# A change to a kernel

A Trainium2 kernel in raw Bass. Each change is traced through the code before it is run; then its result is given, and at the end why.

## The inputs

From the reference program:

~~~python
D_MODEL = 2048
BATCH = 1
SEQ = 256
DEPTH = 1
N_HEADS = 16
QK_NOPE_DIM = 128
QK_ROPE_DIM = 64
QK_HEAD_DIM = QK_NOPE_DIM + QK_ROPE_DIM
V_HEAD_DIM = 128
Q_LORA_RANK = 512
KV_LORA_RANK = 512
ROPE_THETA = 10000.0
Q_BLOCK = 128
POOL_WINDOWS = (2, 4, 8, 16)
POOL_GROUPS = 4
POOL_GROUP_DIM = D_MODEL // 8
POOL_WIDTH = POOL_GROUPS * POOL_GROUP_DIM
N_BRANCHES = 2
D_FF = (8 * D_MODEL + 3 * 256 - 1) // (3 * 256) * 256
EPS = 1e-6
IN_SPLITS = (Q_LORA_RANK, KV_LORA_RANK, QK_ROPE_DIM, POOL_WIDTH, N_BRANCHES * D_MODEL)
D_IN = sum(IN_SPLITS)
CHUNK = 64
SB_HEADS = 8
SB_HEAD_DIM = 128
SB_WIDTH = SB_HEADS * SB_HEAD_DIM
SGU_GROUPS = 8
SGU_GROUP_DIM = 128
SGU_WIDTH = SGU_GROUPS * SGU_GROUP_DIM
SGU_LEN = 128
D_FF_2 = 4 * D_MODEL
IN_COLS = 3 * SB_WIDTH + 2 * SGU_WIDTH + 2 * D_MODEL
_drawn_inputs = setup_inputs
def setup_inputs(seed=0):
    out = dict(first_inputs(seed))
    for name, value in second_inputs(seed + 1).items():
        if name != "x":
            out[name + "_2"] = value
    return out
def setup_inputs(seed=0):
    import zlib
    import numpy as np
    out = dict(_drawn_inputs(seed))
    spreads = {}
    factors = {'attn_norm_g': 4.413,
     'b_gate': 8.0,
     'q_a_norm_g': 8.0,
     'kv_a_norm_g': 8.0,
     'q_norm_g': 8.0,
     'k_norm_g': 8.0,
     'pool_scale': 14.532,
     'ffn_norm_g': 12.816,
     'g_q_2': 200.0,
     'g_k_2': 200.0,
     'sgu_ln_g_2': 38.384,
     'sgu_ln_b_2': 200.0,
     'b_spatial_2': 31.616,
     'g_mix_2': 5.24,
     'g_ff_2': 8.0}
    for name, (base, spread) in spreads.items():
        noise = np.random.default_rng([zlib.crc32(name.encode()), seed]).standard_normal(out[name].shape)
        drawn = base * np.exp(spread * noise) if base else spread * noise
        out[name] = __import__('jax').numpy.asarray(drawn.astype(out[name].dtype))
    for name, factor in factors.items():
        out[name] = (out[name] * factor).astype(out[name].dtype)
    return out
~~~

## The kernel

This version passes the check below. Parts that the changes do not touch are left out, as marked.

~~~python
import numpy as np
import concourse.bass as bass
from concourse import mybir
F32 = mybir.dt.float32
F32R = mybir.dt.float32r
I32 = mybir.dt.int32
ALU = mybir.AluOpType
ACT = mybir.ActivationFunctionType
AX = mybir.AxisListType
P = 128
TOK = 2
S = TOK * P
D = 2048
KC = D // P
N = 512
EPS = 1e-6
Q_RANK, KV_RANK, ROPE, POOL = 512, 512, 64, 1024
NOPE, VDIM, HEADS = 128, 128, 16
QK = NOPE + ROPE
# ... lines 20 to 24 left out
COL_POOL = COL_KR + ROPE
COL_GATE = COL_POOL + POOL
PAIRS = HEADS // 2
# ... lines 28 to 104 left out
    def pair(self, p):
        return (self.panel0 + p) % 2
def two_blocks(nc, x, positions, attn_norm_g, w_in, b_gate, q_a_norm_g, w_q_b, kv_a_norm_g, w_kv_b,
# ... lines 108 to 118 left out
    xres = place("xres", [P, TOK, D])
# ... lines 120 to 140 left out
    k_rope = place("k_rope", [P, 2, S])
# ... lines 142 to 146 left out
    def part(start, *shape):
        size = int(np.prod(shape))
        ap = arena[:, start:start + size]
        if len(shape) == 2:
            return ap.rearrange("p (a b) -> p a b", a=shape[0])
        if len(shape) == 3:
            return ap.rearrange("p (a b c) -> p a b c", a=shape[0], b=shape[1])
        return ap
# ... lines 155 to 160 left out
    q_rows = part(0, TOK, 2, QK)
    k_rows = part(768, TOK, 2, QK)
    v_rows = part(1536, TOK, 2, VDIM)
# ... lines 164 to 175 stand in the diff
    gain_k = part(5312, QK)
    bias = part(5504, N)
# ... lines 178 to 228 left out
    pairs = [nc.alloc_psum_tensor(f"pair{i}", [P, TOK, N], F32) for i in range(2)]
    aux = nc.alloc_psum_tensor("aux", [P, 4, N], F32)
    third = aux[:, 2:4, :]
    tail_bank = [pairs[1][:, 0, :], pairs[1][:, 1, :], aux[:, 0, :]]
    sem = nc.alloc_semaphore
# ... lines 234 to 237 left out
    evac_done = sem("evac_done")
# ... lines 239 to 255 left out
    lhs_hi_ready = sem("lhs_hi_ready")
    lhs_ready = sem("lhs_ready")
# ... lines 258 to 270 left out
    gate_out = sem("gate_out")
    q_sq = sem("q_sq")
# ... lines 273 to 278 stand in the diff
    exp_done = sem("exp_done")
    p_ready = sem("p_ready")
    p_turned = sem("p_turned")
    p_copied = sem("p_copied")
    av_done = sem("av_done")
    av_stored = sem("av_stored")
# ... lines 285 to 290 left out
    moving = sem("moving")
# ... lines 292 to 316 left out
    def token_rows(ap):
        return ap.rearrange("(t p) n -> p t n", p=P)
    block = nc.Block()
    with block:
        @block.sync
        def _(sp):
            def load(at, p, w, col, row0=0, groups=None):
                kch, n = at.panels[p]
                for g in range(kch // 4) if groups is None else groups:
                    k = 2 * g
                    sp.wait_ge(lo_ready, at.gran(p, k) + 2)
                    rows = w[bass.ds(row0 + g * 4 * P, 4 * P), bass.ds(col, n)]
                    sp.dma_start(raw[:, at.raw_slot(p, k), :, 0:n],
                                 rows.rearrange("(c p) n -> p c n", p=P)
                                 ).then_inc(raw_loaded[at.raw_slot(p, k)], 16)
            def move_half(n):
                sp.wait_ge(row_flipped, n + 1)
                r, f, kq = BLOCKS[n - 2]
                sp.wait_ge(lhs_ready, 8 * f + 2 * kq + 2)
# ... lines 336 to 341 left out
            for b in range(4):
                blk = slice(b * N, (b + 1) * N)
                if b == 0:
                    sp.dma_start(xres[:, 0, blk], x[0, 0:P, blk]).then_inc(x_first, 16)
                    sp.dma_start(xres[:, 1, blk], x[0, P:S, blk]).then_inc(x_loaded[0], 16)
                else:
                    sp.dma_start(xres[:, :, blk], token_rows(x[0])[:, :, blk]).then_inc(x_loaded[b], 16)
                if b < 2:
                    rows = w1[b * 4 * P:(b + 1) * 4 * P, COL_POOL:COL_POOL + N].rearrange("(c p) n -> p c n", p=P)
                    sp.dma_start(raw[:, b, 0:2, :], rows[:, 0:2]).then_inc(raw_first[b], 16)
                    sp.dma_start(raw[:, b, 2:4, :], rows[:, 2:4]).then_inc(raw_loaded[b], 16)
                else:
                    load(at, 0, w1, COL_POOL, groups=[b])
            for p, col in enumerate((COL_POOL + N, COL_KR, 0, COL_KV)):
                load(at, p + 1, w1, col)
            with sp.Fori(0, 2) as i:
                for p in range(2):
                    load(At("pool", i), p, w_pool_o[0], i * (2 * N) + p * N)
            def sub(at, p, u):
# ... lines 361 to 378 stand in the diff
            move_half(3)
            load(at, 1, w_out[0], N, groups=[1, 2, 3])
            for p in range(2, 4):
                load(at, p, w_out[0], p * N)
            at = At("ffn_first")
            load(at, 0, w_ffn_gate[0], 0)
# ... lines 385 to 434 left out
            last = At("ffn2_last")
            for j in range(3):
                sp.wait_ge(evac_done, last.panel(5 + j) + 1 + EVAC_CREDIT)
                sp.dma_start(token_rows(out[0])[:, :, j * N:(j + 1) * N],
                             xres[:, :, j * N:(j + 1) * N]).then_inc(out_done, 16)
            for n, (t, c0, c1) in enumerate(TAIL):
                sp.wait_ge(tail_rows, n + 1)
                sp.dma_start(out[0, t * P:(t + 1) * P, c0:c1], xres[:, t, c0:c1]).then_inc(out_done, 16)
            sp.wait_ge(out_done, (3 + len(TAIL)) * 16)
        @block.gpsimd
        def _(pool):
# ... lines 446 to 468 left out
            nc.gpsimd.memset(mix[:, :, D:2 * D], 1.0).then_inc(mix_ones, 1)
            to_all(bias, b_gate[0, 0:N], "bias")
# ... lines 471 to 476 stand in the diff
                    pool.wait_ge(moved_taken, b)
                pool.sem_inc(moving, 1)
# ... lines 479 to 482 left out
            def move_rows(n):
                pool.wait_ge(row_flipped, n + 1)
                if n >= 2:
                    r, f, kq = BLOCKS[n - 2]
                    pool.wait_ge(lhs_ready, 8 * f + 2 * kq + 2)
# ... lines 488 to 519 left out
        def _(act):
            def hi(at, p, k0, k1, after_panel=None):
                for k in range(k0, k1):
                    width = at.panels[p][1] if after_panel is None else after_panel
                    act.wait_ge(raw_loaded[at.raw_slot(p, k)], at.loads(p, k))
                    act.wait_ge(gran_used, at.gran(p, k) + 1)
                    h = (at.gran0 + at.starts[p] + k) % 2
                    nc.scalar.activation(w_hi[:, at.slot(p, k), :, 0:width],
                                         raw[:, at.raw_slot(p, k), 2 * h:2 * h + 2, 0:width],
                                         ACT.Copy).then_inc(hi_ready, 1)
# ... lines 530 to 534 left out
            def squares_of(b, at=None, p=None):
                if at is not None:
                    act.wait_ge(evac_done, at.panel(p) + 1 + EVAC_CREDIT)
# ... lines 538 to 541 left out
                if b == 3:
                    act.sem_inc(sumsq, 1)
# ... lines 544 to 548 left out
            def first_half(b):
                act.wait_ge(raw_first[b], 16)
                act.wait_ge(gran_used, at.gran(0, 2 * b) + 1)
                nc.scalar.activation(w_hi[:, at.slot(0, 2 * b), :, :], raw[:, b, 0:2, :],
                                     ACT.Copy).then_inc(hi_ready, 1)
            def scaled_pieces(kq):
                for p in (2 * kq, 2 * kq + 1):
                    t = p % 2
                    act.wait_ge(scaled, p + 1)
                    nc.scalar.activation(lhs_hi[:, 4 * kq:4 * kq + 4, t * P:(t + 1) * P],
                                         mix[:, t, kq * N:(kq + 1) * N].rearrange("p (c t) -> p c t", c=4),
                                         ACT.Copy).then_inc(lhs_hi_ready, 1)
            def moved_block(n, kq, free):
                act.wait_ge(row_moved[n % 2], pool_moves(n))
                if HALVED[n]:
                    act.wait_ge(half_moved[n % 2], sp_moves(n))
                act.wait_ge(gran_used, free)
                nc.scalar.activation(hid_rows(lhs_hi, 4 * kq), turn_t[n % 2].rearrange("p a n i -> p n a i"),
                                     ACT.Copy).then_inc(lhs_hi_ready, 2)
            def refill(kq):
                nc.scalar.activation(lhs_hi[:, 4 * kq:4 * kq + 4, :], act_t[:, 4 * kq:4 * kq + 4, :],
                                     ACT.Copy).then_inc(lhs_hi_ready, 1)
# ... lines 571 to 582 left out
            act.sem_inc(gran_used, SPLIT)
# ... lines 584 to 607 left out
            def low_squares(p):
# ... lines 609 to 613 left out
                act.sem_inc(sumsq, 1)
            for p in range(2, 5):
                hi(at, p, 0, 4)
                if p == 4:
# ... lines 618 to 622 left out
                    act.sem_inc(kr_sq, 1)
# ... lines 624 to 636 left out
            nxt = At("pool")
# ... lines 638 to 649 left out
            def moved_low():
                act.wait_ge(low_moved, 512)
                for b in range(2):
                    nc.scalar.activation(hid_rows(low_hi, 4 * b), low_t[b].rearrange("p a n i -> p n a i"),
                                         ACT.Copy).then_inc(low_hi_ready, 2)
# ... lines 655 to 664 stand in the diff
                act.drain().then_inc(qk_copied, 1)
            def attend_c(u):
                act.wait_ge(max_ready, u)
                for h in range(2):
                    for t in range(TOK):
                        c = slice(0, P) if t == 0 else slice(P, 3 * P)
                        nc.scalar.activation(probs[:, h, c], probs[:, h, c], ACT.Exp,
                                             bias=row_max[:, 2 * t + h:2 * t + h + 1],
                                             accum_out=row_sum[:, 2 * t + h:2 * t + h + 1])
                act.drain().then_inc(exp_done, 1)
            def attend_d(u):
                act.wait_ge(p_turned, u)
                nc.scalar.activation(p_t, aux[:, 2:4, 0:384], ACT.Copy).then_inc(p_copied, 1)
            def attend_e(u):
                act.wait_ge(av_done, u)
                nc.scalar.activation(act_t[:, bass.ds(u * 2 - 2, 2), :],
                                     aux[:, 0, :].rearrange("p (h t) -> p h t", h=2), ACT.Copy
                                     ).then_inc(av_stored, 1)
            def rows_q(at, p, u):
# ... lines 684 to 726 stand in the diff
                for s in range(2):
                    sub(At("heads", i), 3 * s, i * 2 + (1 + s), True)
            sub(At("heads_last"), 0, PAIRS - 1, True, True)
# ... lines 730 to 736 stand in the diff
            attend_d(PAIRS)
            hi(at, 0, 12, 14)
            attend_e(PAIRS)
            act.drain()
            refill(3)
# ... lines 742 to 744 left out
            at, nxt = At("out"), At("ffn_first")
# ... lines 746 to 752 left out
            def hid_turn(b, c0=0, first=0):
                act.wait_ge(moved, (b + first) * 256 + 256)
                nc.scalar.activation(hid_rows(low_hi, c0), turn_out.rearrange("p a n i -> p n a i"),
                                     ACT.Copy).then_inc(hid_hi_ready, 1)
# ... lines 757 to 762 left out
            act.sem_inc(hid_ready, 1)
# ... lines 764 to 785 left out
            at, nxt = At("ffn_last"), At("in2")
# ... lines 787 to 813 left out
            def qk_moved(b):
                act.wait_ge(moved, 256 * (T_QK + b + 1))
                nc.scalar.activation(hid_rows(qk_t, 4 * b), turn_out.rearrange("p a n i -> p n a i"),
                                     ACT.Copy).then_inc(moved_taken, 1)
# ... lines 818 to 820 left out
            for p in range(1, 10):
# ... lines 822 to 835 left out
                elif p <= 8:
# ... lines 837 to 841 left out
                    if p == 6:
                        act.wait_ge(moved, 256 * (T_WS + 1))
                        nc.scalar.activation(ws_t.rearrange("p g (a i) -> p g a i", a=4),
                                             turn_out.rearrange("p a n i -> p n a i"),
                                             ACT.Copy).then_inc(moved_taken, 1)
# ... lines 847 to 914 left out
            at, nxt = At("out2"), At("ffn2_first")
# ... lines 916 to 944 left out
        def _(dve):
            v = nc.vector
            def lo(at, p, k0, k1, width=None):
                for k in range(k0, k1):
                    n = at.panels[p][1] if width is None else width
                    h = (at.gran0 + at.starts[p] + k) % 2
                    dve.wait_ge(hi_ready, at.gran(p, k) + 1)
                    v.tensor_tensor(w_lo[:, at.slot(p, k), :, 0:n],
                                    raw[:, at.raw_slot(p, k), 2 * h:2 * h + 2, 0:n],
                                    w_hi[:, at.slot(p, k), :, 0:n].bitcast(F32),
                                    ALU.subtract).then_inc(lo_ready, 1)
# ... lines 956 to 975 left out
            def refill(n_hi, kq):
                dve.wait_ge(lhs_hi_ready, n_hi + kq + 1)
                c = slice(4 * kq, 4 * kq + 4)
                v.tensor_tensor(lhs_lo[:, c, :], act_t[:, c, :], lhs_hi[:, c, :].bitcast(F32),
                                ALU.subtract).then_inc(lhs_ready, 2)
# ... lines 981 to 989 left out
            def moved_block(n_hi, n, kq):
                dve.wait_ge(lhs_hi_ready, n_hi + 2 * kq + 2)
                v.tensor_tensor(hid_rows(lhs_lo, 4 * kq), turn_t[n % 2].rearrange("p a n i -> p n a i"),
                                hid_rows(lhs_hi, 4 * kq).bitcast(F32), ALU.subtract).then_inc(lhs_ready, 2)
# ... lines 994 to 1054 left out
            dve.sem_inc(lo_ready, LO_CREDIT)
            dve.sem_inc(evac_done, EVAC_CREDIT)
# ... lines 1057 to 1060 left out
            for b in range(4):
# ... lines 1062 to 1067 left out
                for p in (2 * b, 2 * b + 1):
                    t = p % 2
                    dve.wait_ge(lhs_hi_ready, p + 1)
                    v.tensor_tensor(lhs_lo[:, 4 * b:4 * b + 4, t * P:(t + 1) * P],
                                    mix[:, t, b * N:(b + 1) * N].rearrange("p (c t) -> p c t", c=4),
                                    lhs_hi[:, 4 * b:4 * b + 4, t * P:(t + 1) * P].bitcast(F32),
                                    ALU.subtract).then_inc(lhs_ready, 1)
# ... lines 1075 to 1082 left out
            def low_norm(p, n_sums, n_roots, gains, rows):
# ... lines 1084 to 1090 left out
                dve.drain().then_inc(evac_done, 1)
            for p in range(1, 5):
# ... lines 1093 to 1095 left out
                if p <= 2:
# ... lines 1097 to 1101 left out
                    dve.drain().then_inc(evac_done, 1)
                if p == 2:
                    rope_tables()
                if p == 4:
# ... lines 1106 to 1110 left out
                    dve.drain().then_inc(evac_done, 1)
# ... lines 1112 to 1119 left out
            nxt = At("pool")
# ... lines 1121 to 1128 left out
            for b, rows in enumerate((cq_rows, ckv_rows)):
                v.transpose(low_x[b].rearrange("p f n i -> p n f i"),
                            rows.rearrange("p t (c d) -> p c t d", c=4)).then_inc(low_flipped, 1)
            with dve.Fori(0, 2) as i:
                at = At("pool", i)
                for p in range(2):
                    lo(at, p, 4, 8)
                    panel_done(at, p)
                    v.tensor_copy(mix[:, :, bass.ds(i * (2 * N) + p * N, N)], pairs[at.pair(p)][:]
                                  ).then_inc(evac_done, 1)
# ... lines 1139 to 1142 left out
                                    hid_rows(low_hi, 4 * b).bitcast(F32), ALU.subtract).then_inc(low_ready, 2)
                dve.drain()
# ... lines 1145 to 1157 stand in the diff
                                per_head(inv, 4, ROPE), ALU.mult)
# ... lines 1159 to 1166 stand in the diff
                dve.drain()
                v.tensor_reduce(row_max[:, 0:2], probs[:, :, 0:P], AX.X, ALU.max)
# ... lines 1169 to 1174 stand in the diff
                v.tensor_tensor(probs[:, :, 0:P], probs[:, :, 0:P],
                                row_inv[:, 0:2].unsqueeze(2).broadcast_to([P, 2, P]), ALU.mult)
                v.tensor_tensor(probs[:, :, P:3 * P], probs[:, :, P:3 * P],
                                row_inv[:, 2:4].unsqueeze(2).broadcast_to([P, 2, 2 * P]), ALU.mult)
                dve.drain().then_inc(p_ready, 1)
            def sub(at, p, u, has_last, last=False):
                if has_last:
                    attend_a(u)
                    attend_b(u)
                lo(at, p, 4, 8)
# ... lines 1185 to 1193 stand in the diff
                    v.scalar_tensor_tensor(gate_tmp[:, t, :], pairs[at.pair(p)][:, t, :], x_inv[:, t:t + 1],
                                           bias, ALU.mult, ALU.add)
# ... lines 1196 to 1204 stand in the diff
                qp = pairs[at.pair(p + 1)][:, :, 0:2 * QK].rearrange("p t (h d) -> p t h d", h=2)
                v.tensor_tensor(q_rows, qp, gain_q.unsqueeze(1).unsqueeze(1).broadcast_to([P, TOK, 2, QK]),
                                ALU.mult)
# ... lines 1208 to 1213 stand in the diff
                v.tensor_tensor(m, m, gate_tmp, ALU.mult)
                dve.wait_ge(kv_sq, u + 1)
# ... lines 1216 to 1221 stand in the diff
                dve.drain().then_inc(evac_done, 1)
                lo(at, p + 2, 4, 6, N)
                if last:
                    refill(8, 2)
            sub(At("heads_first"), 0, 0, False)
            dve.wait_ge(mix_ones, 1)
            with dve.Fori(0, (PAIRS - 2) // 2) as i:
# ... lines 1229 to 1231 left out
            def add_branch(pair, col):
# ... lines 1233 to 1235 left out
                dve.drain().then_inc(evac_done, 1)
                v.tensor_tensor(m, m, a, ALU.add)
                dve.drain()
            def add_x(at, p, col, pair=None):
                panel_done(at, p)
                xs = xres[:, :, col:col + N]
                ps = pairs[at.pair(p) if pair is None else pair][:]
# ... lines 1243 to 1251 stand in the diff
            dve.wait_ge(av_stored, PAIRS)
            refill(8, 3)
            dve.sem_inc(side_go, 1)
# ... lines 1255 to 1267 left out
                panel_done(at, 5)
                add_branch(at.pair(5), 3 * N)
# ... lines 1270 to 1275 stand in the diff
                flip_rows(n)
                for p in range(1, 3):
# ... lines 1278 to 1286 left out
            def hid_turn(b, c0=0):
                dve.wait_ge(hid_hi_ready, b + 1)
                v.tensor_tensor(hid_rows(low_lo, c0), turn_out.rearrange("p a n i -> p n a i"),
                                hid_rows(low_hi, c0).bitcast(F32), ALU.subtract).then_inc(moved_taken, 1)
# ... lines 1291 to 1296 left out
            def silu_gate(at, p, b):
# ... lines 1298 to 1301 left out
                dve.drain().then_inc(evac_done, 1)
            def times_up(at, p, b):
# ... lines 1304 to 1307 left out
                dve.drain().then_inc(evac_done, 1)
                dve.sem_inc(hid_ready, 1)
                flip(b, by_chunk(hid))
            dve.drain()
            dve.sem_inc(side_go, 1)
# ... lines 1313 to 1336 left out
            at, nxt = At("ffn_last"), At("in2")
            block(at, NB1 - 2, True)
            dve.wait_ge(loaded["gain"], 32)
# ... lines 1340 to 1353 stand in the diff
            at = At("in2")
            dve.drain()
            dve.sem_inc(side_go, 1)
# ... lines 1357 to 1359 left out
            def qk_norm(p):
# ... lines 1361 to 1369 left out
                rows = qk_rows.rearrange("p t (h d) -> p t h d", h=4)
# ... lines 1371 to 1373 left out
                dve.drain().then_inc(evac_done, 1)
# ... lines 1375 to 1378 left out
            def panel_taken(n):
                dve.wait_ge(gelu_done, n)
                dve.sem_inc(evac_done, 1)
# ... lines 1382 to 1430 left out
            def head2(at, p, head, last=False):
# ... lines 1432 to 1460 left out
                dve.wait_ge(gate_out, head + PAIRS + 1)
                dve.sem_inc(evac_done, 1)
# ... lines 1463 to 1468 left out
            dve.wait_ge(av_stored, 2 * PAIRS)
            def mix_turn(at, i):
# ... lines 1471 to 1473 left out
                dve.drain().then_inc(evac_done, 1)
            dve.sem_inc(side_go, 1)
# ... lines 1476 to 1497 left out
            def relu_square(at, b, src):
# ... lines 1499 to 1502 left out
                dve.drain().then_inc(evac_done, 1)
                dve.sem_inc(hid_ready, 1)
# ... lines 1505 to 1527 left out
            for n, (t, c0, c1) in enumerate(TAIL):
                dve.wait_ge(tail_mm, n + 1)
                v.tensor_tensor(xres[:, t, c0:c1], xres[:, t, c0:c1], tail_bank[n][:, 0:c1 - c0], ALU.add)
# ... lines 1531 to 1537 stand in the diff
                parts = [(c, t, c0 + 2 * k + c, slice(t * P, (t + 1) * P)) for c in range(2) for t in range(TOK)]
                pe.wait_ge(hi_ready, at.gran(p, k) + 1)
# ... lines 1540 to 1545 stand in the diff
                for c, t, ch, tok in parts:
                    mm = nc.tensor.matmul(ps[:, t, 0:n], hi_t[:, ch, tok], w_lo[:, s, c, 0:n], start=False,
                                          stop=stop and 2 * k + c == kch - 1)
                mm.then_inc(gran_used, 1)
            def bank_free(at, p):
                pe.wait_ge(evac_done, at.panel(p) - 1 + EVAC_CREDIT)
            def gemm(at, p, left, c0=0, groups=None, ps=None, start=True, stop=True):
                ps = pairs[at.pair(p)] if ps is None else ps
                kch = at.panels[p][0]
                groups = range(kch // 4) if groups is None else groups
                if groups[0] == 0:
                    bank_free(at, p)
                for g in groups:
                    granule(at, p, 2 * g, left, c0, ps, start, stop)
                    granule(at, p, 2 * g + 1, left, c0, ps, start, stop)
# ... lines 1561 to 1570 stand in the diff
                        pe.wait_ge(x_first, 16)
                    else:
# ... lines 1573 to 1590 left out
            def first_granule(k):
                s = at.slot(0, k)
                ps = pairs[at.pair(0)]
                parts = [(c, t, 2 * k + c, slice(t * P, (t + 1) * P)) for t in range(TOK) for c in range(2)]
                pe.wait_ge(hi_ready, at.gran(0, k) + 1)
                for c, t, ch, tok in parts:
                    if c == 0:
                        pe.wait_ge(lhs_hi_ready, k // 2 * 2 + t + 1)
                    nc.tensor.matmul(ps[:, t, :], lhs_hi[:, ch, tok], w_hi[:, s, c, :], start=ch == 0, stop=False)
                for c, t, ch, tok in parts:
                    if c == 0:
                        pe.wait_ge(lhs_ready, k // 2 * 2 + t + 1)
                    nc.tensor.matmul(ps[:, t, :], lhs_lo[:, ch, tok], w_hi[:, s, c, :], start=False, stop=False)
                pe.wait_ge(lo_ready, at.gran(0, k) + 1 + LO_CREDIT)
                for c, t, ch, tok in parts:
                    mm = nc.tensor.matmul(ps[:, t, :], lhs_hi[:, ch, tok], w_lo[:, s, c, :], start=False,
                                          stop=ch == KC - 1)
                mm.then_inc(gran_used, 1)
# ... lines 1609 to 1618 left out
            for k in range(KC // 2):
                pe.wait_ge(lo_ready, at.gran(2, k) + 1 + LO_CREDIT)
                s = at.slot(2, k)
                for c in range(2):
# ... lines 1623 to 1625 left out
                    mm = nc.tensor.matmul(dst, w_hi[:, s, c, 0:P], lhs_lo[:, ch, :], start=False,
                                          stop=ch == KC - 1)
                mm.then_inc(gran_used, 1)
# ... lines 1629 to 1635 left out
            pe.wait_ge(evac_done, 2 + EVAC_CREDIT)
            pe.wait_ge(loaded["pool"], 32)
            for c in range(8):
# ... lines 1639 to 1641 left out
                mm = nc.tensor.matmul(dst[:, P:S], u_rows[:, 1, ch], pool_a[:, c // 2, S:S + P],
                                      start=False, stop=True)
                if c % 2:
                    mm.then_inc(pool_mm, 1)
            gemm(at, 4, wide)
            pe.wait_ge(pool_out, 1)
            for j in range(8):
                dst = aux[:, j // 2, (j % 2) * S:(j % 2 + 1) * S]
                g, d = j // 2, j % 2
                for c in range(2):
                    mm = nc.tensor.matmul(dst, w_grp[:, g, c, d * P:(d + 1) * P], act_t[:, 2 * g + c, :],
                                          start=c == 0, stop=c == 1)
                if j % 2:
                    mm.then_inc(pool_mm, 1)
            with pe.Fori(0, 2) as i:
                for p in range(2):
# ... lines 1658 to 1665 stand in the diff
                        turn(aux[:, 0, c], q_rows[:, t, h, 0:NOPE])
                        turn(aux[:, 1, c], k_rows[:, t, h, 0:NOPE])
                    c = slice(t * P, (t + 1) * P)
# ... lines 1669 to 1682 stand in the diff
                pe.wait_ge(p_ready, u)
                for h in range(2):
# ... lines 1685 to 1687 left out
            def values(u):
                pe.wait_ge(p_copied, u)
                for h in range(2):
                    dst = aux[:, 0, h * S:(h + 1) * S]
                    nc.tensor.matmul(dst, v_rows[:, 0, h, :], p_t[:, h, 0:S], start=True, stop=False)
                    mm = nc.tensor.matmul(dst[:, P:S], v_rows[:, 1, h, :], p_t[:, h, S:S + P],
# ... lines 1694 to 1716 stand in the diff
                    sub(At("heads", i), 3 * s, i * 2 + (1 + s), True)
            sub(At("heads_last"), 0, PAIRS - 1, True)
            at = At("attn_o")
            pe.wait_ge(lhs_ready, 10)
            gemm(at, 0, wide, groups=[0], stop=False)
            pe.wait_ge(lhs_ready, 12)
# ... lines 1723 to 1733 stand in the diff
            granule(at, 1, 3, wide, 0, pairs[at.pair(1)], stop=False)
            values(PAIRS)
            granule(at, 1, 4, wide, 0, pairs[at.pair(1)], stop=False)
            granule(at, 1, 5, wide, 0, pairs[at.pair(1)], stop=False)
            pe.wait_ge(lhs_ready, 16)
            for p in range(2):
                gemm(at, 2 + p, wide, KC - 4, start=False)
# ... lines 1741 to 1751 stand in the diff
                gemm(at, 1, wide)
                pe.wait_ge(moved_taken, i + 1)
                for j in range(4):
                    gemm(at, 2 + j, low)
# ... lines 1756 to 1759 left out
            pe.wait_ge(moved_taken, NB1)
# ... lines 1761 to 1767 stand in the diff
                    mm = nc.tensor.matmul(aux[:, g // 2, (g % 2) * S:(g % 2 + 1) * S].rearrange("p (t d) -> p t d", t=TOK),
                                          ws_t[:, g, :], vs[:, :, g * P:(g + 1) * P], start=True, stop=True)
                    if g % 2:
                        mm.then_inc(sgu_mm, 1)
# ... lines 1772 to 1776 left out
            def head2(at, p, head):
# ... lines 1778 to 1794 left out
                nc.tensor.matmul(aux[:, 2, P:S], v_head[:, 1, :], att[:, S:S + P], start=False, stop=True
                                 ).then_inc(av_done, 1)
# ... lines 1797 to 1802 left out
            for g in range(2):
                pe.wait_ge(lhs_ready, 8 * 5 + 2 * g + 2)
                gemm(at, 0, wide, 0, [g])
            for g in range(2):
                pe.wait_ge(lhs_ready, 8 * 5 + 2 * g + 6)
                gemm(at, 1, wide, 8, [g])
            with pe.Fori(1, 3) as i:
                gemm(At("mix2", i), 0, wide)
                gemm(At("mix2", i), 1, wide, 8)
            at = At("mix2", 3)
# ... lines 1813 to 1823 stand in the diff
                for j in range(4):
                    gemm(at, 1 + j, low, ps=pairs[j % 2])
# ... lines 1826 to 1834 left out
            for n, (t, c0, c1) in enumerate(TAIL):
                tok, cs = slice(t * P, (t + 1) * P), slice(c0 - 3 * N, c1 - 3 * N)
                for ch in range(4):
                    s, c = at.slot(8, ch // 2), ch % 2
                    ps = tail_bank[n][:, 0:c1 - c0]
                    nc.tensor.matmul(ps, low_hi[:, 4 + ch, tok], w_hi[:, s, c, cs], start=ch == 0, stop=False)
                    nc.tensor.matmul(ps, low_hi[:, 4 + ch, tok], w_lo[:, s, c, cs], start=False, stop=False)
                    mm = nc.tensor.matmul(ps, low_lo[:, 4 + ch, tok], w_hi[:, s, c, cs], start=False, stop=ch == 3)
                mm.then_inc(tail_mm, 1)
# ... lines 1844 to 1863 left out
        lo = np.maximum(dst + 1 - w, 0)
# ... lines 1865 to 1882 left out
~~~

## The check

Each version is built for the chip and then run in the instruction-level simulator with its race detector on. The run must end, and the outputs must be finite and agree with the reference within bounds. A version can fail by a data race, a semaphore race, a deadlock, NaN or inf, wrong values, a read of memory that it has not written, or a refusal by the build. The simulator fills memory that was never written with NaN and refuses most reads of bytes that still belong to an earlier tile.

## Change 1, to the kernel above

~~~diff
--- before.py
+++ after.py
@@ -164,12 +164,15 @@
     q_tn = part(2048, 2, S)
     k_tn = part(2560, 2, S)
     p_t = part(2048, 2, 384)
-    q_rope = part(3072, S)
+    q_rope = part(2560, S)
+    last_q_rope = part(3072, S)
+    qk_x = xres[:, 0, 0:1536].rearrange("p (f n i) -> p f n i", f=4, n=12)
+    qk_m = xres[:, 1, 0:1536].rearrange("p (a n i) -> p a n i", a=4, n=12)
     k_rope_rows = part(3584, TOK, 2, ROPE)
     q_rope_rows = part(3840, TOK, 2, ROPE)
     gate_tmp = part(3072, TOK, N)
     probs = part(4096, 2, 384)
-    squares = part(4096, TOK, 2, QK)
+    squares = xres[:, 0, 0:TOK * 2 * QK].rearrange("p (t h d) -> p t h d", t=TOK, h=2)
     rope_a = part(4096, TOK, 2, ROPE)
     rope_b = part(4352, TOK, 2, ROPE)
     gain_q = part(5120, QK)
@@ -273,6 +276,11 @@
     kv_sq = sem("kv_sq")
     qk_done = sem("qk_done")
     qk_turned = sem("qk_turned")
+    qk_flipped = sem("qk_flipped")
+    qk_moved_pool = sem("qk_moved_pool")
+    qk_moved_sp = sem("qk_moved_sp")
+    v_taken = sem("v_taken")
+    x_again = sem("x_again")
     qk_copied = sem("qk_copied")
     scored = sem("scored")
     max_ready = sem("max_ready")
@@ -361,18 +369,28 @@
                 load(at, p, w1, u * N + COL_GATE)
                 load(at, p + 1, w_q_b[0], u * (2 * QK))
                 load(at, p + 2, w_kv_b[0], (u * P) * 4)
+            def move_qk(u):
+                sp.wait_ge(qk_flipped, u)
+                for f in range(2, 4):
+                    for a in range(4):
+                        sp.dma_start(qk_m[f * 32:(f + 1) * 32, a], qk_x[a * 32:(a + 1) * 32, f]
+                                     ).then_inc(qk_moved_sp, 16)
             sub(At("heads_first"), 0, 0)
             with sp.Fori(0, (PAIRS - 2) // 2) as i:
                 for s in range(2):
                     sub(At("heads", i), 3 * s, i * 2 + (1 + s))
+                    move_qk(i * 2 + (1 + s))
             sub(At("heads_last"), 0, PAIRS - 1)
+            move_qk(PAIRS - 1)
             at = At("attn_o")
             for p in range(2):
                 load(at, p, w_attn_o[0], p * N)
             for p in range(2):
                 load(at, 2 + p, w_attn_o[0], p * N, (KC - 4) * P)
-            for p in range(2, 4):
-                load(at, 2 + p, w_attn_o[0], p * N)
+            load(at, 4, w_attn_o[0], 2 * N)
+            sp.wait_ge(qk_done, 1)
+            sp.dma_start(xres[:, :, 0:1536], token_rows(x[0])[:, :, 0:1536]).then_inc(x_again, 16)
+            load(at, 5, w_attn_o[0], 3 * N)
             at = At("out")
             load(at, 0, w_out[0], 0)
             load(at, 1, w_out[0], N, groups=[0])
@@ -471,6 +489,12 @@
             with pool.Fori(1, PAIRS) as u:
                 pool.wait_ge(bias_used, u)
                 to_all(bias, b_gate[0, bass.ds(u * N, N)], "bias")
+                pool.wait_ge(qk_flipped, u)
+                pool.sem_inc(moving, 1)
+                for f in range(2):
+                    for a in range(4):
+                        pool.dma_start(qk_m[f * 32:(f + 1) * 32, a], qk_x[a * 32:(a + 1) * 32, f]
+                                       ).then_inc(qk_moved_pool, 16)
             def move(b, first=False, src=turn_in, dst=turn_out):
                 pool.wait_ge(flipped, b + 1)
                 if not first:
@@ -655,10 +679,24 @@
             def attend_a(u):
                 root(u + 2, inv, inv)
             def attend_b(u):
-                act.wait_ge(qk_turned, u)
+                act.wait_ge(qk_moved_pool, u * 128)
+                act.wait_ge(qk_moved_sp, u * 128)
+                def moved_rows(n0, n1):
+                    return qk_m[:, :, n0:n1, :].rearrange("p a n i -> p n a i")
+                nc.scalar.activation(q_tn.rearrange("p h (t a i) -> p (h t) a i", t=TOK, a=4), moved_rows(0, 4),
+                                     ACT.Copy)
+                nc.scalar.activation(q_rope.rearrange("p (t a i) -> p t a i", t=TOK, a=4), moved_rows(8, 10),
+                                     ACT.Copy)
+                for h in range(2):
+                    own = slice(h * ROPE, (h + 1) * ROPE)
+                    nc.scalar.activation(k_rope[own, h, :].rearrange("p (t a i) -> p t a i", t=TOK, a=4),
+                                         qk_m[own, :, 10:12, :].rearrange("p a n i -> p n a i"), ACT.Copy)
+                act.drain().then_inc(qk_copied, 1)
+            def last_b():
+                act.wait_ge(qk_turned, 1)
                 nc.scalar.activation(q_tn, aux[:, 0, :].rearrange("p (h t) -> p h t", h=2), ACT.Copy)
                 nc.scalar.activation(k_tn, aux[:, 1, :].rearrange("p (h t) -> p h t", h=2), ACT.Copy)
-                nc.scalar.activation(q_rope, aux[:, 2, 0:S], ACT.Copy)
+                nc.scalar.activation(last_q_rope, aux[:, 2, 0:S], ACT.Copy)
                 for h in range(2):
                     own = slice(h * ROPE, (h + 1) * ROPE)
                     nc.scalar.activation(k_rope[own, h, :], aux[own, 3, 0:S], ACT.Copy)
@@ -684,43 +722,45 @@
                 panel_done(at, p)
                 nc.scalar.activation(squares, pairs[at.pair(p)][:, :, 0:2 * QK].rearrange(
                     "p t (h d) -> p t h d", h=2), ACT.Square).then_inc(q_sq, 1)
-            def rows_kv(at, p, u):
+            def rows_kv(at, p, u, has_last):
                 panel_done(at, p)
                 kv = pairs[at.pair(p)][:].rearrange("p t (h d) -> p t h d", h=2)
                 act.wait_ge(q_sq, u * 2 + 2)
-                nc.scalar.activation(squares[:, :, :, 0:NOPE], kv[:, :, :, 0:NOPE], ACT.Square)
-                nc.scalar.activation(v_rows, kv[:, :, :, NOPE:NOPE + VDIM], ACT.Copy)
-                act.drain().then_inc(kv_sq, 1)
+                nc.scalar.activation(squares[:, :, :, 0:NOPE], kv[:, :, :, 0:NOPE], ACT.Square).then_inc(kv_sq, 1)
+                if has_last:
+                    act.wait_ge(av_done, u)
+                nc.scalar.activation(v_rows, kv[:, :, :, NOPE:NOPE + VDIM], ACT.Copy).then_inc(v_taken, 1)
             def sub(at, p, u, has_last, last=False):
                 if has_last:
                     attend_a(u)
-                hi(at, p, 4, 6)
-                hi(at, p, 6, 8)
-                if has_last:
-                    attend_b(u)
-                else:
+                hi(at, p, 4, 8)
+                if not has_last:
                     moved_low()
                 hi(at, p + 1, 0, 2)
                 if has_last:
-                    attend_c(u)
+                    attend_b(u)
                 hi(at, p + 2, 0, 2)
-                if has_last:
-                    attend_d(u)
                 if last:
                     panel_done(at, p)
                     refill(0)
                 act.wait_ge(gate_in, u + 1)
                 nc.scalar.activation(gate_tmp, gate_tmp, ACT.Sigmoid).then_inc(gate_out, 1)
+                if has_last:
+                    attend_c(u)
+                hi(at, p + 2, 2, 3, N)
                 rows_q(at, p + 1, u)
+                hi(at, p + 2, 3, 4, N)
+                if has_last:
+                    attend_d(u)
+                if last:
+                    refill(1)
+                hi(at, p + 2, 4, 5, N)
+                rows_kv(at, p + 2, u, has_last)
                 if has_last:
                     attend_e(u)
-                hi(at, p + 2, 2, 4, N)
+                hi(at, p + 2, 5, 6, N)
                 if last:
                     act.drain()
-                    refill(1)
-                rows_kv(at, p + 2, u)
-                hi(at, p + 2, 4, 6, N)
-                if last:
                     refill(2)
             sub(At("heads_first"), 0, 0, False)
             with act.Fori(0, (PAIRS - 2) // 2) as i:
@@ -730,7 +770,7 @@
             at = At("attn_o")
             attend_a(PAIRS)
             hi(at, 0, 4, 8)
-            attend_b(PAIRS)
+            last_b()
             hi(at, 0, 8, 10)
             attend_c(PAIRS)
             hi(at, 0, 10, 12)
@@ -1145,13 +1185,15 @@
             def per_head(scales, first, n):
                 return scales[:, first:first + 4].rearrange("p (t h) -> p t h", t=TOK).unsqueeze(3).broadcast_to(
                     [P, TOK, 2, n])
-            def attend_a(u):
+            def attend_a(u, between=None):
                 v.tensor_tensor(ss[:, 4:8].rearrange("p (t h) -> p t h", t=TOK),
                                 ss[:, 4:8].rearrange("p (t h) -> p t h", t=TOK),
                                 kr_ss.unsqueeze(2).broadcast_to([P, TOK, 2]), ALU.add)
                 dve.drain()
                 inverse_root(u + 2, inv, ss, QK)
                 v.tensor_tensor(q_rows, q_rows, per_head(inv, 0, QK), ALU.mult)
+                if between is not None:
+                    between()
                 v.tensor_tensor(k_rows[:, :, :, 0:NOPE], k_rows[:, :, :, 0:NOPE], per_head(inv, 4, NOPE),
                                 ALU.mult)
                 v.tensor_tensor(k_rope_rows, krr[:].unsqueeze(2).broadcast_to([P, TOK, 2, ROPE]),
@@ -1159,8 +1201,17 @@
                 dve.drain()
             def attend_b(u):
                 rope(q_rope_rows, q_rows[:, :, :, NOPE:QK], rope_a, rope_b, 2)
-                dve.sem_inc(qk_done, 1)
-            def attend_c(u):
+                if u is None:
+                    dve.sem_inc(qk_done, 1)
+                    return
+                for n, rows in ((0, q_rows), (4, k_rows)):
+                    v.transpose(qk_x[:, :, n:n + 4, :].rearrange("p f n i -> p n f i"),
+                                rows[:, :, :, 0:NOPE].rearrange("p t h d -> p h t d"))
+                for n, rows in ((8, q_rope_rows), (10, k_rope_rows)):
+                    v.transpose(qk_x[:, :, n:n + 2, :].rearrange("p f n i -> p n f i"),
+                                rows.rearrange("p t h d -> p t (h d)"))
+                dve.drain().then_inc(qk_flipped, 1)
+            def attend_c(u, between=None):
                 dve.wait_ge(scored, u)
                 v.scalar_tensor_tensor(probs, aux[:, 0:2, 0:384], SM_SCALE,
                                        causal.unsqueeze(1).broadcast_to([P, 2, 384]), ALU.mult, ALU.add)
@@ -1169,6 +1220,8 @@
                 v.tensor_reduce(row_max[:, 2:4], probs[:, :, P:3 * P], AX.X, ALU.max)
                 dve.drain()
                 v.tensor_scalar(row_max, row_max, -1.0, None, ALU.mult).then_inc(max_ready, 1)
+                if between is not None:
+                    between()
                 dve.wait_ge(exp_done, u)
                 v.reciprocal(row_inv, row_sum)
                 dve.drain()
@@ -1185,9 +1238,7 @@
                 if not has_last:
                     moved_low()
                 lo(at, p + 1, 0, 2)
-                if has_last:
-                    attend_c(u)
-                lo(at, p + 2, 0, 2)
+                lo(at, p + 2, 0, 1)
                 panel_done(at, p)
                 dve.wait_ge(loaded["bias"], u * 16 + 16)
                 for t in range(TOK):
@@ -1196,9 +1247,10 @@
                 dve.drain().then_inc(evac_done, 1)
                 dve.sem_inc(gate_in, 1)
                 dve.sem_inc(bias_used, 1)
-                if last:
-                    dve.wait_ge(av_stored, PAIRS - 2)
-                    refill(8, 0)
+                if has_last:
+                    attend_c(u, lambda: lo(at, p + 2, 1, 2))
+                else:
+                    lo(at, p + 2, 1, 2)
                 dve.wait_ge(q_sq, u * 2 + 1)
                 v.tensor_reduce(ss[:, 0:4].rearrange("p (t h) -> p t h", t=TOK), squares, AX.X, ALU.add)
                 dve.drain().then_inc(q_sq, 1)
@@ -1208,6 +1260,8 @@
                 dve.drain().then_inc(evac_done, 1)
                 lo(at, p + 2, 2, 4, N)
                 if last:
+                    dve.wait_ge(av_stored, PAIRS - 2)
+                    refill(8, 0)
                     refill(8, 1)
                 dve.wait_ge(gate_out, u + 1)
                 m = mix[:, :, bass.ds(u * N, N)]
@@ -1216,6 +1270,7 @@
                 v.tensor_reduce(ss[:, 4:8].rearrange("p (t h) -> p t h", t=TOK), squares[:, :, :, 0:NOPE],
                                 AX.X, ALU.add)
                 kp = pairs[at.pair(p + 2)][:].rearrange("p t (h d) -> p t h d", h=2)[:, :, :, 0:NOPE]
+                dve.wait_ge(v_taken, u + 1)
                 v.tensor_tensor(k_rows[:, :, :, 0:NOPE], kp,
                                 gain_k[:, 0:NOPE].unsqueeze(1).unsqueeze(1).broadcast_to([P, TOK, 2, NOPE]),
                                 ALU.mult)
@@ -1243,9 +1298,9 @@
                 v.tensor_tensor(xs, xs, ps, ALU.add)
                 dve.drain().then_inc(evac_done, 1)
             at = At("attn_o")
-            attend_a(PAIRS)
-            attend_b(PAIRS)
-            lo(at, 0, 4, 10)
+            attend_a(PAIRS, lambda: lo(at, 0, 4, 5))
+            attend_b(None)
+            lo(at, 0, 5, 10)
             attend_c(PAIRS)
             lo(at, 0, 10, 14)
             dve.sem_inc(evac_done, 2)
@@ -1270,6 +1325,8 @@
             bridge(12, 0, at, 5, At("out"), last_branch)
             def out_panels(at, nxt, n_hi, n, n_gains):
                 lo(at, 0, 8, 12)
+                if n_gains == 1:
+                    dve.wait_ge(x_again, 16)
                 add_x(at, 0, 0)
                 dve.wait_ge(loaded["gain"], 16 * n_gains)
                 gained(0)
@@ -1340,14 +1397,13 @@
             for j in range(4):
                 lo(at, 6 + j, 4, 5)
                 add_x(at, 6 + j, j * N)
+                if j >= 2:
+                    moved_block(28, 6 + j, j - 2)
                 gained(j)
                 flip_rows(8 + j)
-                if j >= 2:
-                    moved_block(28, 6 + j, j - 2)
                 lo(at, 6 + j, 5, 6)
-            lo(nxt, 0, 4, 5)
             moved_block(28, 10, 2)
-            lo(nxt, 0, 5, 7)
+            lo(nxt, 0, 4, 7)
             moved_block(28, 11, 3)
             lo(nxt, 0, 7, 8)
             dve.sem_inc(qk2_sq, 1)
@@ -1531,7 +1587,7 @@
                 dve.drain().then_inc(tail_rows, 1)
         @block.tensor
         def _(pe):
-            def granule(at, p, k, left, c0, ps, start=True, stop=True):
+            def granule(at, p, k, left, c0, ps, start=True, stop=True, low_part=None):
                 kch, n = at.panels[p]
                 hi_t, lo_t = left
                 s = at.slot(p, k)
@@ -1540,6 +1596,8 @@
                 for c, t, ch, tok in parts:
                     nc.tensor.matmul(ps[:, t, 0:n], hi_t[:, ch, tok], w_hi[:, s, c, 0:n],
                                      start=start and k == 0 and c == 0, stop=False)
+                if low_part is not None:
+                    pe.wait_ge(lhs_ready, low_part)
                 for c, t, ch, tok in parts:
                     nc.tensor.matmul(ps[:, t, 0:n], lo_t[:, ch, tok], w_hi[:, s, c, 0:n], start=False, stop=False)
                 pe.wait_ge(lo_ready, at.gran(p, k) + 1 + LO_CREDIT)
@@ -1561,10 +1619,12 @@
             wide, low = (lhs_hi, lhs_lo), (low_hi, low_lo)
             def turn(dst, src):
                 return nc.tensor.transpose(dst, src, ident[0:src.shape[0], :])
-            def gemm_after(at, f, left, c0=0, ps=None):
+            def gemm_after(at, f, n_hi):
+                bank_free(at, 0)
                 for g in range(4):
-                    pe.wait_ge(lhs_ready, 8 * f + 2 * g + 2)
-                    gemm(at, 0, left, c0, [g], ps)
+                    pe.wait_ge(lhs_hi_ready, n_hi + 2 * g + 2)
+                    granule(at, 0, 2 * g, wide, 0, pairs[at.pair(0)], low_part=8 * f + 2 * g + 2)
+                    granule(at, 0, 2 * g + 1, wide, 0, pairs[at.pair(0)])
             def x_pieces(kq):
                 for p in (2 * kq, 2 * kq + 1):
                     if p == 0:
@@ -1658,8 +1718,8 @@
                     for g in range(2):
                         pe.wait_ge(low_ready, 4 * g + 4)
                         gemm(At("pool", i), p, low, groups=[g])
-            def turn_qk(u):
-                pe.wait_ge(qk_done, u)
+            def turn_qk():
+                pe.wait_ge(qk_done, 1)
                 for t in range(TOK):
                     for h in range(2):
                         c = slice(h * S + t * P, h * S + (t + 1) * P)
@@ -1669,14 +1729,20 @@
                     turn(aux[:, 2, c], q_rope_rows[:, t].rearrange("p h d -> p (h d)"))
                     ins = turn(aux[:, 3, c], k_rope_rows[:, t].rearrange("p h d -> p (h d)"))
                 ins.then_inc(qk_turned, 1)
-            def score(u):
+            def score(u, last=False):
                 pe.wait_ge(qk_copied, u)
                 parts = [(h, t, slice(t * P, (2 * t + 1) * P)) for h in range(2) for t in range(TOK)]
                 for h, t, c in parts:
-                    nc.tensor.matmul(aux[:, h, c], q_tn[:, h, t * P:(t + 1) * P], k_tn[:, h, 0:(t + 1) * P],
-                                     start=t == 0, stop=False)
+                    if last:
+                        nc.tensor.matmul(aux[:, h, c], q_tn[:, h, t * P:(t + 1) * P], k_tn[:, h, 0:(t + 1) * P],
+                                         start=t == 0, stop=False)
+                    else:
+                        nc.tensor.matmul(aux[:, h, c].rearrange("p (n a i) -> p n a i", a=4, i=32),
+                                         q_tn[:, h, t * P:(t + 1) * P],
+                                         qk_m[:, :, 4 + 2 * h:5 + 2 * h + t, :].rearrange("p a n i -> p n a i"),
+                                         start=t == 0, stop=False)
                 for h, t, c in parts:
-                    mm = nc.tensor.matmul(aux[:, h, c], q_rope[:, t * P:(t + 1) * P],
+                    mm = nc.tensor.matmul(aux[:, h, c], (last_q_rope if last else q_rope)[:, t * P:(t + 1) * P],
                                           k_rope[:, h, 0:(t + 1) * P], start=False, stop=t == 1)
                 mm.then_inc(scored, 1)
             def turn_p(u):
@@ -1694,23 +1760,19 @@
                                           start=False, stop=True)
                 mm.then_inc(av_done, 1)
             def sub(at, p, u, has_last):
-                gemm(at, p, wide, groups=[0, 1])
-                if has_last:
-                    turn_qk(u)
-                gemm(at, p, wide, groups=[2])
+                gemm(at, p, wide)
                 if has_last:
                     score(u)
-                gemm(at, p, wide, groups=[3])
-                if not has_last:
+                else:
                     pe.wait_ge(low_ready, 12)
-                bank_free(at, p + 1)
-                granule(at, p + 1, 0, low, 0, pairs[at.pair(p + 1)])
+                gemm(at, p + 1, low)
+                bank_free(at, p + 2)
+                granule(at, p + 2, 0, low, 4, pairs[at.pair(p + 2)])
                 if has_last:
                     turn_p(u)
-                granule(at, p + 1, 1, low, 0, pairs[at.pair(p + 1)])
+                granule(at, p + 2, 1, low, 4, pairs[at.pair(p + 2)])
                 if has_last:
                     values(u)
-                gemm(at, p + 2, low, 4)
             sub(At("heads_first"), 0, 0, False)
             with pe.Fori(0, (PAIRS - 2) // 2) as i:
                 for s in range(2):
@@ -1723,11 +1785,11 @@
             gemm(at, 0, wide, groups=[1], stop=False)
             pe.wait_ge(lhs_ready, 14)
             granule(at, 0, 4, wide, 0, pairs[at.pair(0)], stop=False)
-            turn_qk(PAIRS)
+            turn_qk()
             granule(at, 0, 5, wide, 0, pairs[at.pair(0)], stop=False)
+            score(PAIRS, True)
             bank_free(at, 1)
             granule(at, 1, 0, wide, 0, pairs[at.pair(1)], stop=False)
-            score(PAIRS)
             granule(at, 1, 1, wide, 0, pairs[at.pair(1)], stop=False)
             granule(at, 1, 2, wide, 0, pairs[at.pair(1)], stop=False)
             turn_p(PAIRS)
@@ -1741,11 +1803,11 @@
             gemm(at, 4, wide)
             gemm(at, 5, wide)
             at = At("out")
-            gemm_after(at, 2, wide)
+            gemm_after(at, 2, 12)
             for p in range(1, 4):
                 gemm(at, p, wide)
             at = At("ffn_first")
-            gemm_after(at, 3, wide)
+            gemm_after(at, 3, 20)
             gemm(at, 1, wide)
             def block(at, i, last=False):
                 gemm(at, 0, wide)
@@ -1761,7 +1823,7 @@
             for j in range(4):
                 gemm(at, 6 + j, low, 4)
             at = At("in2")
-            gemm_after(at, 4, wide)
+            gemm_after(at, 4, 28)
             def spatial():
                 pe.wait_ge(ln_done, 1)
                 for g in range(GROUPS):
@@ -1813,11 +1875,11 @@
             for kq in range(4):
                 gemm(at, kq // 2, wide, kq // 2 * 8, [kq % 2])
             at = At("out2")
-            gemm_after(at, 6, wide)
+            gemm_after(at, 6, 40)
             for p in range(1, 4):
                 gemm(at, p, wide)
             at = At("ffn2_first")
-            gemm_after(at, 7, wide)
+            gemm_after(at, 7, 48)
             def block2(at, i, last=False):
                 gemm(at, 0, wide, ps=third)
                 pe.wait_ge(moved_taken, i + (NB1 + T_FF2 + 1))
~~~

### Trace

1. Inventory of the diff.
- Arena: `q_rope` moves to 2560; `last_q_rope` takes 3072. `qk_x`, `qk_m` and `squares` become views of `xres`.
- Semaphores: `qk_flipped`, `qk_moved_pool`, `qk_moved_sp`, `v_taken`, `x_again`.
- SP: `move_qk(u)` after each sub from u=1; reload of `xres` columns 0:1536 after `qk_done`.
- Pool: eight DMAs per u, plus `sem_inc(moving, 1)`.
- ACT: `attend_b` copies from `qk_m`; `last_b` keeps the PSUM path; `rows_kv` and the order in `sub` change.
- DVE: `attend_b` does four block transposes; `attend_c` moves behind the gate evacuation; `refill(8, 0)` is later; `x_again` is awaited; `moved_block` is earlier in ffn_last.
- PE: `score` reads `qk_m`; `turn_qk` runs once; `sub` is reordered; `gemm_after` splits its waits by `low_part`.

2. Layout: does the flip plus move give a true transpose? DVE transposes 32×32 blocks, so `qk_x[a*32+r, f, n, i]` holds row a*32+i, feature f*32+r. The DMA puts it at `qk_m[f*32+r, a, n, i]`: partition is feature, (a, i) is token. Slots: q uses n = h*2+t (0..3), k uses 4+2h+t, q rope 8+t, k rope 10+t. `moved_rows(0, 4)` into `(h t) a i` matches. Score slice `4+2h:5+2h+t` has t+1 slots of 128 columns, equal to c, and its output is viewed as (n a i). Rope features are (h d), so `own` picks the matching partitions. The layout holds.

3. Operands: `xres` and `k_rope` are both made by `place` with no type given, and `k_rope` already served as a moving operand. The score output for t=1 is columns 128:384 of one bank; h picks bank 0 or 1. `start=t == 0` clears the bank, and t=1 overwrites clear bits, which agrees with the Trainium skill's page on PSUM. Each DMA has partitions in dim 0 only, 32 rows by 384 elements.

4. Semaphore counts: each u gives 8 DMAs × 16 = 128 on each of pool and SP. u=1 waits 128, u=4 512, u=7 896. DMAs of u+1 issue only after `qk_flipped` u+1, which follows `scored` u, which follows `qk_copied` u. Only the full sum meets each wait, as the DMA page of the Trainium skill requires. `qk_copied` is 7 from `attend_b` and 8 from `last_b`, matching `score(PAIRS, True)`. `qk_done` rises once and is awaited at 1. No printed line reads `moving`; whether a left-out line does, and so what its seven extra increments do, cannot be followed.

5. Do `squares` (xres[:,0,0:768]) and `qk_x` (0:1536) collide? ACT's `rows_q(u)` comes after `attend_b(u)`, which awaited all DMAs reading `qk_x`. DVE's next transposes follow its own reduction of the kv squares behind `kv_sq`. `rows_kv` awaits `q_sq` 2u+2, after DVE read the q squares. Ordered.

6. `qk_m` reuse: ACT reads it before `qk_copied`, PE reads it before `scored` u; DVE awaits `scored` u before flipping u+1. Closed by `dve.wait_ge(scored, u)`.

7. Arena overlaps: `p_t` is 2048..2816, over `q_tn` and the new `q_rope`. `attend_d` writes it after `p_turned`, and PE issues `turn_p` after score. The next `q_tn` write follows `attend_e`'s `av_done` wait. `gate_tmp` (3072..4095) overlies `k_rope_rows` and `q_rope_rows`; DVE now reads those itself and drains first. `last_q_rope` is written after `qk_turned`, later than the last `gate_tmp` product. `rope_a` overlies `probs`: does PE still read `probs` when DVE starts rope u+1? DVE awaited `kv_sq` u+1, which ACT raises after `attend_d(u)` saw `p_turned` u. Closed.

8. `rows_kv`: `v_rows` of pair u must not overwrite those `values(u)` reads; `act.wait_ge(av_done, u)` holds it. DVE's `kp` read shares banks with ACT's V copy, and `dve.wait_ge(v_taken, u + 1)` keeps the engines apart.

9. `aux`: `values(u)` writes bank 0 after DVE read it (`p_ready`). `score(u+1)` waits on `qk_copied`, which ACT raises after `attend_e(u)`. Banks 2 and 3 are read in `attend_d(u)`, before any later `turn_p`. At the end, `turn_qk` follows `lhs_ready` 14, hence ACT's `refill(2)` after `attend_e(7)` and a drain.

10. Deadlock in a middle sub, u=3. ACT: root, hi gate 4..7, hi q, then the move wait. DVE needs only the root to flip; pool's bias for u=3 needs `bias_used` 3 from sub 2; SP has queued the sub's loads already. So the moves finish. PE: whole gate panel, then score. DVE: lo gate, lo q, `lo(p+2, 0, 1)`, gate evacuation, then `scored`. ACT's sigmoid needs that `gate_in`; hi for kv granule 0 precedes it. Exp follows `max_ready`; `lo(p+2, 1, 2)` stands before the `exp_done` wait. PE's kv granule 0 has its lo and its free bank (gate evacuated); `turn_p` awaits `p_ready`; granule 1 has its lo; `values` awaits `attend_d`, which ACT issues before `rows_kv`. `rows_kv` then sees the panel and `av_done`. No cycle.

11. Last sub: `refill(8, 1)` on DVE awaits ACT's `refill(1)`, placed after `attend_d(7)`; `p_ready` 7 was already given. act_t chunks 4..7 are stored by u=3,4, ahead of ACT's drains in `attend_b(7)` and `attend_c(7)`, so the drain removed before it is not missed. `refill(8, 2)` follows ACT's `refill(2)`.

12. attn_o: PE's granule 4 needs lo 4, now issued inside `attend_a` before `qk_done`. PE then turns, and granule 5 has lo 5 after `attend_b(None)`. ACT's `last_b` follows hi 4..7. SP's wait on `qk_done` stands after panel 4's loads; DVE raises it without needing panel 5. No cycle.

13. Reload: could SP overwrite live scratch? `qk_done` comes after DVE's `scored` 7, its last squares read and ACT's copies. DVE awaits `x_again` before the first `add_x` when `n_gains == 1`. The call is left out, but gain waits are 16*n_gains and ffn_last waits 32, so out is the call with 1. Columns 1536:2048 are never scratch.

14. `gemm_after`: bases 12, 20, 28, 40, 48. x pieces give 8 and four refills 12; moved blocks add 8 each, 20, 28, 36; four mix refills give 40, then 48. They agree, with the f=5 step partly unseen. `low_part` holds the lo reads. `bank_free` stays first.

15. ffn_last: `moved_block(28, 8, 0)` needs row 8, flipped at j=0; `flip_rows(10)` now follows it. Row 11's move awaits block 9's `lhs_ready`, given earlier. `lo(nxt, 0, 4, 5)` now stands behind block 10; SP's order of half moves and loads there is left out, so that corner stays open.

16. Weighing: no fault appears in the printed lines. The riskiest new access is PE's read of `qk_m` in `xres` beside later DMAs, closed by DVE's `scored` wait before the next flip. The unseen lines around `moving` and in2's SP order carry the remaining risk. The forecast is a pass.

Verdict before the run: it passes the check (chance of passing: 82 in 100).

### Result

The version passed the check.

## Why change 1 passed

A near version failed with a data race:

~~~text
PsumBankConflict: PSUM bank conflict (core 0): DVE READ(pair1) and the earlier Activation READ(pair1) both use PSUM bank 2, partitions 0-31, and nothing orders them: the earlier instruction is Activation instruction #119 and engine DVE is only synchronized with Activation instructions through #118.
Prior Instruction I-1911 : ACT Activation out=[dt.float32@arena_70_set+1536:[[6144, 128], [1, 512]]] in=[dt.float32@pair1_set+128:[[1024, 128], [256, 4], [1, 128]], 0, 1, 0] func=ActivationFunctionType.Copy  update:S[v_taken]++1
[cut]
~~~

From that version to this one:

~~~diff
--- before.py
+++ after.py
@@ -1271,10 +1271,9 @@
                                 AX.X, ALU.add)
                 kp = pairs[at.pair(p + 2)][:].rearrange("p t (h d) -> p t h d", h=2)[:, :, :, 0:NOPE]
+                dve.wait_ge(v_taken, u + 1)
                 v.tensor_tensor(k_rows[:, :, :, 0:NOPE], kp,
                                 gain_k[:, 0:NOPE].unsqueeze(1).unsqueeze(1).broadcast_to([P, TOK, 2, NOPE]),
                                 ALU.mult)
-                dve.drain()
-                dve.wait_ge(v_taken, u + 1)
-                dve.sem_inc(evac_done, 1)
+                dve.drain().then_inc(evac_done, 1)
                 lo(at, p + 2, 4, 6, N)
                 if last:
~~~

The change splits ACT's work on the kv panel. The Square increments `kv_sq`; the later V copy, `nc.scalar.activation(v_rows, kv[:, :, :, NOPE:NOPE + VDIM], ACT.Copy).then_inc(v_taken, 1)`, runs after it. The earlier kernel raised `kv_sq` only after both instructions and a drain, so that one wait also covered the copy. Now DVE's `kv_sq` wait covers only the Square, while `kp` lies in the same PSUM banks that the copy reads. `dve.wait_ge(v_taken, u + 1)`, placed before the `tensor_tensor` on `kp`, restores the order.

The near version had that wait after the multiply, just before the evacuation increment. Its message reports a DVE read of `pair1`, whose instruction line is cut, against this copy: the prior instruction is the ACT Copy that updates `v_taken`, and DVE is synchronized with Activation only through #118 while the copy is #119; #118 is likely the Square. Both accesses are reads, of different columns.

The rule comes from the message and from the Trainium skill's PSUM page: two engines on one bank and 32-partition quadrant collide, reads against reads included. Moving the wait up also lets `dve.drain().then_inc(evac_done, 1)` release the panel only after both engines are done.

The trace in hindsight. The forecast was right. Step 8 decided it: it noted that `kp` shares banks with ACT's V copy and closed that with the `v_taken` wait, the line whose late position broke the near version. Step 16 ranked PE's read of `qk_m` as riskiest instead; the run shown points to the bank sharing. Recounted: eight DMAs of 16 give 128 per u, 896 at u=7; the `gemm_after` bases 12, 20, 28, 40, 48 follow from 8 pieces, four refills, 8 per set of moved blocks and, between 36 and 40, the four mix refills of f=5. Steps 4, 13, 14 and 15 rest partly on left-out lines: whether any line reads `moving`, the `out_panels` call, the step at f=5, and in2's SP order. The pass settles those doubts for the simulator, not for the chip.

To carry over. When one semaphore that covered two reads of a PSUM panel is split in two, check that the other engine waits for the later read before its own first access to those banks, not merely before it releases the panel.
